# A change to a kernel

A Trainium2 kernel in Tile for eight cores. Each change is traced through the code before it is run; then its result is given, and at the end why.

## The inputs

From the reference program:

~~~python
D_MODEL = 1024
BATCH = 1
SEQ = 512
DEPTH = 2
CHUNK = 64
Q_BLOCK = 128
HEAD_DIM = 64
D_MIX = D_MODEL
A_HEADS = 6
A_LEFT_CHUNKS = 8
A_REL_MAX = 128
A_NUM_REL = CHUNK + A_REL_MAX
B_HEADS = 5
IDX_HEADS = 8
IDX_DIM = 32
TOPK_MAX = 256
C_HEADS = 5
C_Q_RANK = 384
C_KV_RANK = 256
C_NOPE = 64
C_ROPE = 32
C_V = 64
D_FF = 2816
ROPE_THETA = 10000.0
EPS = 1e-6
NEG = -1e30
A_W = A_HEADS * HEAD_DIM
B_W = B_HEADS * HEAD_DIM
C_W = C_HEADS * C_V
IN_SIZES = (A_W, A_W, A_W, B_W, B_W, B_W, IDX_HEADS * IDX_DIM, IDX_DIM, IDX_HEADS,
            C_Q_RANK, C_KV_RANK, C_ROPE)
D_IN = 3 * A_W + 3 * B_W + IDX_HEADS * IDX_DIM + IDX_DIM + IDX_HEADS + C_Q_RANK + C_KV_RANK + C_ROPE
kernel_name = "hybrid_streaming_chunkattn_dsa_mla_macaron"
_drawn_inputs = setup_float32
def setup_float32(seed: int = 0) -> dict:
    key = jax.random.key(0)
    ks = jax.random.split(key, 20)
    f32 = jnp.float32
    def nrm(k, shape, scale):
        return jax.random.normal(k, shape, f32) * scale
    def gain(k, n):
        return 1.0 + 0.02 * jax.random.normal(k, (DEPTH, n), f32)
    return {
        "x": jax.random.normal(ks[0], (BATCH, SEQ, D_MODEL), f32),
        "ffn1_norm": gain(ks[1], D_MODEL),
        "ffn1_w_gate": nrm(ks[2], (DEPTH, D_MODEL, D_FF), D_MODEL ** -0.5),
        "ffn1_w_up": nrm(ks[3], (DEPTH, D_MODEL, D_FF), D_MODEL ** -0.5),
        "ffn1_w_down": nrm(ks[4], (DEPTH, D_FF, D_MODEL), D_FF ** -0.5),
        "mix_norm": gain(ks[5], D_MODEL),
        "w_in": nrm(ks[6], (DEPTH, D_MODEL, D_IN), D_MODEL ** -0.5),
        "a_rel_bias": nrm(ks[7], (DEPTH, A_HEADS, A_NUM_REL), 0.1),
        "c_q_norm": gain(ks[8], C_Q_RANK),
        "c_kv_norm": gain(ks[9], C_KV_RANK),
        "c_w_uq": nrm(ks[10], (DEPTH, C_Q_RANK, C_HEADS * (C_NOPE + C_ROPE)), C_Q_RANK ** -0.5),
        "c_w_ukv": nrm(ks[11], (DEPTH, C_KV_RANK, C_HEADS * (C_NOPE + C_V)), C_KV_RANK ** -0.5),
        "w_out": nrm(ks[12], (DEPTH, D_MIX, D_MODEL), D_MIX ** -0.5),
        "ffn2_norm": gain(ks[13], D_MODEL),
        "ffn2_w_gate": nrm(ks[14], (DEPTH, D_MODEL, D_FF), D_MODEL ** -0.5),
        "ffn2_w_up": nrm(ks[15], (DEPTH, D_MODEL, D_FF), D_MODEL ** -0.5),
        "ffn2_w_down": nrm(ks[16], (DEPTH, D_FF, D_MODEL), D_FF ** -0.5),
        "final_norm": 1.0 + 0.02 * jax.random.normal(ks[17], (D_MODEL,), f32),
    }
def setup_float32(seed=0):
    import zlib
    import numpy as np
    out = dict(_drawn_inputs(seed))
    spreads = {}
    factors = {'ffn1_norm': 3.369,
     'mix_norm': 3.299,
     'a_rel_bias': 5.274,
     'c_q_norm': 8.0,
     'c_kv_norm': 8.0,
     'ffn2_norm': 4.291,
     'final_norm': 2.871}
    for name, (base, spread) in spreads.items():
        noise = np.random.default_rng([zlib.crc32(name.encode()), seed]).standard_normal(out[name].shape)
        drawn = base * np.exp(spread * noise) if base else spread * noise
        out[name] = __import__('jax').numpy.asarray(drawn.astype(out[name].dtype))
    for name, factor in factors.items():
        out[name] = (out[name] * factor).astype(out[name].dtype)
    return out
def setup_inputs():
    return {k: jnp.asarray(v).astype(jnp.bfloat16) for k, v in setup_float32(0).items()}
~~~

## The kernel

This version passes the check below. Parts that the changes do not touch are left out, as marked.

~~~python
import numpy as np
import ml_dtypes
import concourse.bass as bass
from concourse import mybir
F16 = mybir.dt.float16
F32 = mybir.dt.float32
BF = mybir.dt.bfloat16
ACT = mybir.ActivationFunctionType
ALU = mybir.AluOpType
AX = mybir.AxisListType
PSUM = bass.MemoryType.PSUM
G8 = [list(range(8))]
ALL = ("core_a", "core_b", "hbm")
EPS = 1e-6
NSTEP = 19
# ... lines 16 to 24 left out
def _tables():
# ... lines 26 to 61 left out
    t["ch"] = np.eye(128, dtype=np.float32).astype(np.float16)
# ... lines 63 to 71 left out
def kernel(tc, ins, outs):
    nc = tc.nc
    V, S, P, GP = nc.vector, nc.scalar, nc.tensor, nc.gpsimd
    tabs = {k: nc.inline_tensor(v, name="tab_" + k) for k, v in _tables().items()}
    from contextlib import ExitStack
    with ExitStack() as es:
        cpool = es.enter_context(tc.tile_pool(name="const", bufs=1))
        wpool = es.enter_context(tc.tile_pool(name="ffw", bufs=2))
        apool = es.enter_context(tc.tile_pool(name="atw", bufs=1))
        spool = es.enter_context(tc.tile_pool(name="sb", bufs=1))
        tpool = es.enter_context(tc.tile_pool(name="tmp", bufs=1))
        t2pool = es.enter_context(tc.tile_pool(name="tmp2", bufs=2))
        t3pool = es.enter_context(tc.tile_pool(name="tmp3", bufs=3))
        fpool = es.enter_context(tc.tile_pool(name="tmpf", bufs=5))
        ps = es.enter_context(tc.tile_pool(name="ps", bufs=6, space=PSUM))
        pm = es.enter_context(tc.tile_pool(name="pm", bufs=2, space=PSUM))
        def acc():
# ... lines 89 to 94 stand in the diff
        idb, jjb, twob, oneb = (cb[:, i * 128:(i + 1) * 128] for i in range(4))
        msel = cb[:, 512:768]
        X4 = spool.tile([128, 4, 1024], BF, name="b2")
        for h in range(2):
            nc.sync.dma_start(out=X4[:, :, h * 512:(h + 1) * 512], in_=ins["x"][0, :, h * 512:(h + 1) * 512].rearrange("(a p) c -> p a c", p=128))
        gst = cpool.tile([66, 128], BF, name="gst")
        goff = {}
        row = 0
        for nm in ("ffn1_norm", "mix_norm", "ffn2_norm", "c_q_norm", "c_kv_norm", "final_norm"):
            src = ins[nm]
            if nm == "final_norm":
                v = src[:].rearrange("(t p) -> t p", p=128)
            else:
                v = src[:, :].rearrange("l (t p) -> (l t) p", p=128)
            n = v.shape[0]
            S.dma_start(out=gst[row:row + n, :], in_=v)
            goff[nm] = (row, n // 2 if nm != "final_norm" else n)
            row += n
        cf = cpool.tile([128, 448], F32, name="cf")
        GP.dma_start(out=cf[:], in_=tabs["cf"][:, :])
        r64, r32, ii2, onef = cf[:, 0:128], cf[:, 128:256], cf[:, 256:320], cf[:, 320:448]
        idh = cpool.tile([128, 128], F16, name="idh")
# ... lines 117 to 123 left out
        def pump(n, after=None):
# ... lines 125 to 155 left out
        def plan_wo(l):
            wo = apool.tile([128, 8, 1024], BF, name="wo")
# ... lines 158 to 190 left out
        gps = pm.tile([128, 66], BF, name="sm")
# ... lines 192 to 194 left out
        def gain(nm, l):
            r0, n = goff[nm]
            return gains[:, r0 + l * n: r0 + (l + 1) * n]
# ... lines 198 to 201 left out
            tp = ps.tile([128, 512], BF, name="acc")
# ... lines 203 to 206 left out
        xT = spool.tile([128, 8, 64], F32, name="xT")
        def load_residual():
            xps = pm.tile([128, 8, 64], BF, name="sm")
# ... lines 210 to 213 left out
        mhalf = cpool.tile([64, 2], F32, name="mhalf")
        GP.memset(mhalf[:], -0.5)
        mone = cpool.tile([128, 1], F32, name="mone")
        GP.memset(mone[:], -1.0)
        rv = cpool.tile([64, 1], F32, name="rv")
        GP.memset(rv[:], 1.0)
        GR = cpool.tile([128, 8, 64], F32, name="GR")
        sq = cpool.tile([128, 8, 64], F32, name="sq")
        QD = cpool.tile([128, 2, 8, 128], F16, name="QD")
        GP.memset(QD[:], 0.0)
        QI = cpool.tile([128, 2, 8, 64], F16, name="QI")
        GP.memset(QI[:], 0.0)
        XB = cpool.tile([128, 6, 64], F32, name="XB")
        GP.memset(XB[:], 0.0)
# ... lines 228 to 230 left out
        def build_bias():
            bps = pm.tile([96, 2, 12], BF, name="sm")
            for i in range(2):
                P.transpose(bps[:, i, :], brow[:, i * 96:(i + 1) * 96], idb[0:12, 0:12])
            V.tensor_copy(bT[:], bps[:])
            ev = fpool.tile([12, 576], BF, name="f2k")
            for c0, c1 in ((0, 288), (288, 576)):
                p_ = sm()
                for i in range(2):
                    P.matmul(p_[0:12, 0:288], lhsT=bT[:, i, :], rhs=toep[:, i, c0:c1], start=(i == 0), stop=(i == 1))
                V.tensor_copy(ev[:, c0:c1], p_[0:12, 0:288])
            GP.dma_start(out=edr[:, :], in_=ev[:])
        def load_bias(l):
            bt = cpool.tile([128, 3, 512], BF, name="bias")
            base = edr[:, :]
            for t in range(3):
                for g in range(2):
                    hrow = l * 6 + 2 * t + g
                    src = bass.AP(base.tensor, hrow * 576, [[1, 64], [1, 512]])
# ... lines 250 to 256 stand in the diff
        def flat3(v4):
            return v4.rearrange("p r k t -> p r (k t)")
        def exchange(*jobs):
            with tc.collective(replica_groups=G8, shared_outs=[j[0] for j in jobs], sems=len(jobs)) as cc:
                for (o, i, kw), sem in zip(jobs, cc.sems):
                    inc = cc.remote_dma_broadcast_einops(o, i, remote_sem=sem, **kw)
                    cc.wait_inc(sem, inc, acquire=[o])
        def warm(n, after=None):
            p_ = sm()
            if after is not None:
                P.matmul(p_[0:1, 0:1], lhsT=after, rhs=after, start=True, stop=True)
            for _ in range(n):
                P.matmul(p_[:], lhsT=idb, rhs=cb[:, 0:512], start=True, stop=True)
        AG = dict(repeat="R p c -> S p R c")
        state = {}
        def start_norm(precise):
            state["hi"] = tpool.tile([128, 8, 64], F16, name="nhi8")
            state["lo"] = tpool.tile([128, 8, 64], F16, name="nlo8") if precise else None
        def norm_piece(pc):
            a, b_ = pc
            hi, lo = state["hi"], state["lo"]
            if lo is None:
                V.tensor_tensor(hi[:, a:b_, :], xT[:, a:b_, :], GR[:, a:b_, :], op=ALU.mult)
            else:
                xg = fpool.tile([128, b_ - a, 64], F32, name="f2k")
                V.tensor_tensor(xg[:], xT[:, a:b_, :], GR[:, a:b_, :], op=ALU.mult)
                S.copy(hi[:, a:b_, :], xg[:])
                V.tensor_tensor(lo[:, a:b_, :], xg[:], hi[:, a:b_, :], op=ALU.subtract)
            S.activation(sq[:, a:b_, :], xT[:, a:b_, :], ACT.Square)
        def rs_a():
            p_ = sm()
            for k in range(8):
                P.matmul(p_[0:64, 0:1], lhsT=sq[:, k, :], rhs=onef[:, 0:1], start=(k == 0), stop=(k == 7))
            vv = tpool.tile([64, 2], F32, name="nv")
            V.tensor_scalar(vv[:, 0:1], p_[0:64, 0:1], 1.0 / 1024, EPS, op0=ALU.mult, op1=ALU.add)
            V.tensor_scalar(vv[:, 1:2], vv[:, 0:1], rv[:], None, op0=ALU.mult)
            pw_ = tpool.tile([64, 2], F32, name="nrs")
            GP.tensor_tensor(pw_[:], vv[:], mhalf[:], op=ALU.pow)
            V.reciprocal(rv[:], vv[:, 0:1])
            return pw_
        def rs_b(pw_, nxt):
            dr = tpool.tile([64, 2, 64], F32, name="ndr")
            for i in range(2):
                V.tensor_scalar(dr[:, i, :], ii2[0:64, :], pw_[:, i:i + 1], None, op0=ALU.mult)
            p2_ = sm()
            P.matmul(p2_[:, 0:128], lhsT=onef[0:64, :], rhs=dr[:], start=True, stop=True)
            rc = tpool.tile([128, 2, 64], F32, name="rc")
            V.tensor_copy(rc[:], p2_[:, 0:128].rearrange("p (a b) -> p a b", b=64))
            GP.tensor_tensor(GR[:], gain(*nxt).unsqueeze(2).to_broadcast([128, 8, 64]),
                             rc[:, 0, :].unsqueeze(1).to_broadcast([128, 8, 64]), op=ALU.mult)
            return rc
        def ffn(l, which, precise, nxt, nxt_precise, npre=0, mid=None):
            wg, wu, wd = ffw[l, which]
            MS = (128, 128, 96)
# ... lines 311 to 321 left out
            def silu(f):
                M = MS[f]
                CB = CBs[0]
                gs = fpool.tile([128, 512], F32, name="f2k")
                V.tensor_tensor(gs[0:M, :], G[f][0:M, :], CB[0:M], op=ALU.mult)
                th = fpool.tile([128, 512], F32, name="f2k")
                S.activation(th[0:M, :], gs[0:M, :], ACT.Tanh, scale=0.5)
                us = fpool.tile([128, 512], F32, name="f2k")
                V.tensor_tensor(us[0:M, :], U[f][0:M, :], CB[0:M], op=ALU.mult)
                V.scalar_tensor_tensor(gs[0:M, :], th[0:M, :], 1.0, gs[0:M, :], op0=ALU.add, op1=ALU.mult)
                hi = spool.tile([128, 512], F16, name=f"ah{f}")
                if precise:
                    V.tensor_tensor(us[0:M, :], gs[0:M, :], us[0:M, :], op=ALU.mult)
                    S.copy(hi[0:M, :], us[0:M, :])
                    lo = spool.tile([128, 512], F16, name=f"al{f}")
                    V.tensor_tensor(lo[0:M, :], us[0:M, :], hi[0:M, :], op=ALU.subtract)
                    acts.append((hi, lo))
                else:
                    V.tensor_tensor(hi[0:M, :], gs[0:M, :], us[0:M, :], op=ALU.mult)
                    acts.append((hi,))
            def gates(f, ks, i):
                for w, o in ((wg, G[f]), (wu, U[f])):
                    for k in ks:
                        mm = P.matmul(o[0:MS[f], :], lhsT=w[:, k, f * 128:f * 128 + MS[f]], rhs=rhs[i][k],
                                      start=(i == 0 and k == 0), stop=(i == np_ - 1 and k == 7))
                return mm
            for f in range(3):
                G.append(acc())
                U.append(acc())
                if precise:
                    for k in range(8):
# ... lines 353 to 360 stand in the diff
                        load_residual()
                    pw_ = rs_a()
                if f == 1:
                    rc = rs_b(pw_, nxt)
                    CBt = spool.tile([128, 8, 64], F32, name="CB")
                    exchange((CBt[:], rc[:, 1, :], AG))
# ... lines 367 to 372 left out
            yp = [spool.tile([128, 4096], F16, name=f"b{2 + i}") for i in range(np_)]
            yr = [spool.tile([128, 4096], F16, name=f"b{i}") for i in range(np_)]
            ys = {}
            def down(dt, fs):
                if dt not in ys:
                    ys[dt] = acc()
                y = ys[dt]
                for f in fs:
                    for j, a in enumerate(acts[f]):
                        P.matmul(y[:], lhsT=wd[0:MS[f], f, dt * 128:(dt + 1) * 128], rhs=a[0:MS[f], :],
# ... lines 383 to 386 left out
                pc = PC[0] if dt < PC[0][1] else PC[1]
                dst = piece(yp[0], pc)[:, :, dt - pc[0], :]
                if dt % 2 == 0 or precise:
                    S.copy(dst, yv)
                else:
                    V.tensor_copy(dst, yv)
                if precise:
                    V.tensor_tensor(piece(yp[1], pc)[:, :, dt - pc[0], :], yv, dst, op=ALU.subtract)
# ... lines 395 to 404 left out
            for pc in PC:
                y = sm()
                n = 0
                w_ = (pc[1] - pc[0]) * 64
                for i in range(np_):
                    v_ = flat3(piece(yr[i], pc))
                    for r in range(8):
                        P.matmul(y[:, 0:w_], lhsT=idh[:], rhs=v_[:, r, :], start=(n == 0), stop=(n == 8 * np_ - 1))
                        n += 1
                xv = xT[:, pc[0]:pc[1], :].rearrange("p a b -> p (a b)")
                V.scalar_tensor_tensor(xv, y[:, 0:w_], 0.25, xv, op0=ALU.mult, op1=ALU.add)
                norm_piece(pc)
        def attn(l, precise, nxt):
            w, wrep, uqn, uqr, ukn, ukv = attw[l]
            hs = [state["hi"]] + ([state["lo"]] if precise else [])
            nh = len(hs)
            bias = biases[l]
            def proj(out, col):
                n = 0
                for p_ in hs:
                    for k in range(8):
                        P.matmul(out, lhsT=col(w[k]) if not isinstance(col, int) else wrep[:, k, col].rearrange("p a b -> p (a b)"), rhs=p_[:, k, :], start=(n == 0), stop=(n == 8 * nh - 1))
                        n += 1
            def cols(a, n=128):
                return lambda t: t[:, a:a + n]
            def b64(v, n):
                return v.unsqueeze(1).to_broadcast([v.shape[0], n, 64])
            def r64v(p_, n):
                return p_[:, 0:n * 64].rearrange("p (a b) -> p a b", b=64)
            def rot(x, nt, rm, ci):
                p_ = sm()
                P.matmul(p_[:, 0:nt * 64], lhsT=rm, rhs=x, start=True, stop=True)
                t1 = fpool.tile([128, 8, 64], F32, name="f2k")
                GP.tensor_tensor(t1[:, 0:nt, :], x, b64(ropet[:, ci, :], nt), op=ALU.mult)
# ... lines 439 to 450 stand in the diff
                for p_ in hs:
                    for k in range(8):
                        P.matmul(pw[64 * g:64 * g + 64, 0:8], lhsT=p_[:, k, :], rhs=w[k][:, 2400:2408],
                                 start=(n == 0), stop=(n == 8 * nh - 1))
                        n += 1
# ... lines 456 to 464 stand in the diff
            xi = fpool.tile([128, 4, 64], F32, name="f2k")
            V.tensor_tensor(xi[:], r64v(pI, 4), b64(cb_, 4), op=ALU.mult)
            t1, t2 = rot(xi[:], 4, r32, 2)
            cb8 = tpool.tile([128, 64], F32, name="cb8")
            GP.tensor_scalar(cb8[:], cb_, 0.125, None, op0=ALU.mult)
            iw = tpool.tile([128, 4], F32, name="iw")
            V.tensor_copy(iw[0:64, :], pw[0:64, 0:8:2])
            V.tensor_copy(iw[64:128, :], pw[64:128, 1:8:2])
            ri = fpool.tile([128, 4, 64], F32, name="f2k")
            V.tensor_tensor(ri[:], t1[:, 0:4, :], t2[:, 0:4, :], op=ALU.add)
            NI = 2 if precise else 1
            rh = spool.tile([128, 2, 4, 64], F16, name="al0")
            ksrc = spool.tile([128, 3, 64], F16, name="ksrc")
            S.copy(rh[:, 0], ri[:])
            S.copy(ksrc[:, 0:3:2, :], ri[:, 2:4, :])
            if precise:
                V.tensor_tensor(rh[:, 1], ri[:], rh[:, 0], op=ALU.subtract)
# ... lines 482 to 485 left out
            KX = spool.tile([128, 3072], F16, name="b2")
            KI = KX[:, 0:1536].rearrange("p (r a b) -> p r a b", r=8, a=3)
            KR = KI[:, :, 2, :]
            KL = KX[:, 1536:3072].rearrange("p (r b) -> p r b", r=8)
            exchange((KX[:, 0:1536].rearrange("p (r b) -> p r b", r=8), ksrc[:].rearrange("p a b -> p (a b)"), AG))
            for j in range(4):
# ... lines 492 to 501 stand in the diff
                sl = slice(64 * g, 64 * g + 64)
                V.tensor_tensor(QD[sl, 0, 0:3, 64 * g:64 * g + 64], pAv[sl, 0:3, :], b64(cb8[sl], 3), op=ALU.mult)
            vs = spool.tile([64, 1024], F16, name="tok")
            for c0, wc, n_ in ((0, 768, 384), (384, 1792, 320)):
                pv = sm()
                for k in range(8):
                    P.matmul(pv[0:64, 0:n_], lhsT=hs[0][:, k, :], rhs=w[k][:, wc:wc + n_], start=(k == 0), stop=(k == 7))
                S.activation(vs[:, c0:c0 + n_], pv[0:64, 0:n_], ACT.Copy, scale=cv)
            KT = spool.tile([128, 4096], F16, name="b1")
            KTa = KT[:, 0:1536].rearrange("p (r b) -> p r b", r=8)
            KTb = KT[:, 1536:4096].rearrange("p (r b) -> p r b", r=8)
            KTav = KTa.rearrange("p r (t k) -> p r t k", k=64)
            KTbv = KTb.rearrange("p r (t k) -> p r t k", k=64)
# ... lines 515 to 529 stand in the diff
            def dots(p4):
# ... lines 531 to 554 stand in the diff
            rl.append(dots(3))
            wsum(2, rl[2])
            wsum(3, rl[3])
            def bisect():
                sS = spool.tile([64, 512], F32, name="CB")
                rmx = tpool.tile([64, 1], F32, name="rmx")
                lo_ = tpool.tile([64, NSTEP + 1], F32, name="lo_")
                b_ = tpool.tile([64, NSTEP + 1], F32, name="b_")
                g_ = tpool.tile([64, NSTEP + 1], F32, name="g_")
                V.tensor_reduce(rmx[:], pS[0:64, :], axis=AX.X, op=ALU.max)
                V.tensor_reduce(lo_[:, 0:1], pS[0:64, :], axis=AX.X, op=ALU.min)
                V.tensor_tensor(sS[:], pS[0:64, :], maskt[0:64, :], op=ALU.add)
                rng = tpool.tile([64, 1], F32, name="rng")
                V.tensor_tensor(rng[:], rmx[:], lo_[:, 0:1], op=ALU.subtract)
                st = tpool.tile([64, NSTEP + 1], F32, name="steps")
                V.tensor_scalar(st[:], p2[:], rng[:], None, op0=ALU.mult)
                mB = spool.tile([64, 512], BF, name="al1")
                cnt = tpool.tile([64, NSTEP], F32, name="cnt")
# ... lines 573 to 575 left out
                for i in range(NSTEP):
                    base, off = (col(lo_, 0), col(st, 0)) if i == 0 else (col(b_, i), col(g_, i - 1))
                    V.scalar_tensor_tensor(mB[:], sS[:], base, off.to_broadcast([64, 512]), op0=ALU.subtract, op1=ALU.is_ge,
                                           accum_out=col(cnt, i))
                    if i > 0:
                        V.tensor_scalar(col(lo_, i), col(lo_, i - 1), col(g_, i - 1), None, op0=ALU.add)
                    V.tensor_scalar(col(g_, i), col(cnt, i), 127.5, col(st, i), op0=ALU.is_ge, op1=ALU.mult)
                    if i + 1 < NSTEP:
                        V.tensor_scalar(col(b_, i + 1), col(lo_, i), col(st, i + 1), None, op0=ALU.add)
                    yield g_[:, i:i + 1]
                V.tensor_tensor(col(lo_, NSTEP), col(lo_, NSTEP - 1), col(g_, NSTEP - 1), op=ALU.add)
                V.tensor_scalar(mB[:], sS[:], col(lo_, NSTEP), -1e30, op0=ALU.is_lt, op1=ALU.mult)
                got.append(mB)
            gen = bisect()
            got = []
            def bis(n):
                r = None
# ... lines 593 to 627 stand in the diff
            def scores_mm(t, last=True):
                s_ = acc()
                mm = []
                if t < 3:
                    mm.append((jjb, bias[:, t, :]))
                kt = KTav[:, :, t, :] if t < 3 else KTbv[:, :, t - 3, :]
                mm.append((QD[:, 0, t, :], kt))
                if precise and t >= 5:
                    mm.append((QD[:, 1, t, :], kt))
                    mm.append((QD[:, 0, t, :], KLv[:, :, t - 5, :]))
                if t >= 5:
                    mm.append((qr[0:KRR, 2 * t - 10:2 * t - 8, :], KR[0:KRR, :, :]))
                    mm.append((msel[0:1, 0:128] if t == 5 else msel[0:1, 128:256], maskt[0:1, :]))
                for n, (a, b_) in enumerate(mm):
                    mi = P.matmul(s_[:], lhsT=a, rhs=b_, start=(n == 0), stop=(t not in (3, 4, 5) and n == len(mm) - 1))
                banks[t] = s_
                return mi
            def smax(t):
                s_ = banks[t]
                nmx = t3pool.tile([128, 1], F32, name="nmx")
                V.tensor_reduce(nmx[:], s_[:], axis=AX.X, op=ALU.max, negate=True)
                pr = t3pool.tile([128, 512], F16, name="pr")
                den = t3pool.tile([128, 1], F32, name="den")
                S.activation(pr[:], s_[:], ACT.Exp, bias=nmx[:], accum_out=den[:])
                return pr, den
            def diag(pr, den, fast=False):
                rd = t3pool.tile([128, 1], F32, name="rd")
                if fast:
                    V.reciprocal(rd[:], den[:])
                else:
                    GP.tensor_tensor(rd[:], den[:], mone[:], op=ALU.pow)
                dg = t3pool.tile([128, 128], F16, name="dg")
                (V if fast else GP).tensor_scalar(dg[:], idh[:], rd[:], None, op0=ALU.mult)
                return pr, dg
            def transp(pr, dg):
                pt = acc()
                for b_ in range(4):
                    P.matmul(pt[:, b_ * 128:(b_ + 1) * 128], lhsT=pr[:, b_::4], rhs=dg[:], start=True, stop=True)
                pts = t2pool.tile([128, 4, 128], F16, name="pts")
                S.copy(pts[:], pt[:].rearrange("p (a b) -> p a b", b=128))
                return pts
            def values(t, pts):
                po = sm()
                for g in range(2):
                    for b_ in range(4):
                        P.matmul(po[64 * g:64 * g + 64, 0:64], lhsT=VT[:, b_, (2 * t + g) * 64:(2 * t + g + 1) * 64],
                                 rhs=pts[:, b_, 64 * g:64 * g + 64], start=(b_ == 0), stop=(b_ == 3))
                S.copy(oT[:, t, :], po[:, 0:64])
            def cproj(out, nk, col, parts):
                n = 0
                for p_ in parts:
                    for k in range(nk):
                        P.matmul(out, lhsT=col(k), rhs=p_[:, k, :], start=(n == 0), stop=(n == len(parts) * nk - 1))
# ... lines 681 to 687 stand in the diff
            cproj(pK[:, 128:192], 2, hd(ukn, 3, 2), ckv)
            pKv = r64v(pK, 3)
            S.copy(kts[64:128, 5, :], pKv[64:128, 0, :])
            S.copy(kts[:, 6:8, :], pKv[:, 1:3, :])
            if precise:
                klo = spool.tile([128, 3, 64], F16, name="klo")
# ... lines 694 to 707 stand in the diff
                         rhs=ukv[:, k, :].rearrange("p (h c) -> p h c", c=128)[:, :, 64:128], start=(k == 0), stop=(k == 1))
            vc = vs[:, 704:1024]
            S.copy(vc, pv[0:64, 0:320])
            jobs = [(KTb, kts[:, 3:8, :].rearrange("p a b -> p (a b)"), AG)]
            if precise:
                jobs.append((KL, klo[:].rearrange("p a b -> p (a b)"), AG))
                KLv = KL.rearrange("p r (t k) -> p r t k", k=64)
# ... lines 715 to 722 stand in the diff
            cproj(pQ[:, 64:128], 3, hd(uqn, 1, 2), cq)
            cproj(pQ[:, 128:192], 3, hd(uqn, 3, 2), cq)
            for g in range(2):
                sl = slice(64 * g, 64 * g + 64)
# ... lines 727 to 750 stand in the diff
            GP.tensor_tensor(qr[:, 1:6, :], t1[:, 0:5, :], t2[:, 0:5, :], op=ALU.add)
            if precise:
# ... lines 753 to 806 stand in the diff
            for t in (3, 4, 5):
                ss[t] = smax(t)
            for t in (3, 4, 5):
                ds[t] = diag(*ss[t], True)
# ... lines 811 to 834 stand in the diff
            P.transpose(yt[:, k, :], state["hi"][:, k, :], idh[:])
        pw_ = rs_a()
        yo = spool.tile([64, 1024], BF, name="tok")
        S.activation(yo[:], yt[:].rearrange("p a b -> p (a b)"), ACT.Copy, scale=pw_[:, 1:2])
        YO = spool.tile([128, 4, 1024], BF, name="b3")
        exchange((YO[:], yo[:], dict(repeat="R (a b) c -> S (R a) b c", sizes=dict(a=16, b=4))))
        nc.sync.dma_start(out=outs[0][0].rearrange("(p b) c -> p b c", b=4), in_=YO[:])
~~~

## The check

Each version is built for the chip and then run in the instruction-level simulator with its race detector on. The run must end, and the outputs must be finite and agree with the reference within bounds. A version can fail by a data race, a semaphore race, a deadlock, NaN or inf, wrong values, a read of memory that it has not written, or a refusal by the build. The simulator fills memory that was never written with NaN and refuses most reads of bytes that still belong to an earlier tile. Tile gives a tile its slot at its first write; tiles of one tag take their slots in the order in which the code first writes them, while other ready work may be reordered; a deadlock over slots is found when the kernel is built. The race detector takes semaphore waits and drains, with what follows from them, as order. Queue order serves between TensorE's matmuls and transposes, except in the row-tile case below; on another engine it does not order a compute instruction's write after an earlier compute instruction's read, whatever the distance. It also counts as data races, when nothing orders them, two engines on one PSUM bank and 32-partition quadrant, reads included; two matmuls from different row tiles of one tiling mode into one bank and quadrant; and two Pool instructions in which different Q7 cores both read or both write the same 16 partitions, the cores being counted from each operand's start partition. A wait on an engine's compute instruction covers its earlier compute instructions. Most reads of SBUF or PSUM bytes last written under another tensor's name are refused, padding included.

## Change 1, to the kernel above

~~~diff
--- before.py
+++ after.py
@@ -89,6 +89,7 @@
             return ps.tile([128, 512], F32, name="acc")
         def sm():
             return pm.tile([128, 512], F32, name="sm")
+        es.enter_context(tc.manual_schedule(engines={mybir.EngineType.PE, mybir.EngineType.Activation, mybir.EngineType.DVE}))
         pid = nc.sync.partition_id()
         cb = cpool.tile([128, 768], BF, name="cb")
         GP.dma_start(out=cb[:], in_=tabs["cb"][:, :])
@@ -250,7 +251,7 @@
                     S.dma_start(out=bt[g * 64:(g + 1) * 64, t, :], in_=src)
             GP.tensor_tensor(bt[:], bt[:], maskt[:].unsqueeze(1).to_broadcast([128, 3, 512]), op=ALU.add)
             biases[l] = bt
-        PC = ((0, 6), (6, 8))
+        PC = ((0, 5), (5, 8))
         def piece(flat, pc):
             a, b_ = pc
             return flat[:, a * 512:b_ * 512].rearrange("p (r k t) -> p r k t", r=8, t=64)
@@ -353,8 +354,8 @@
                         for i in range(2):
                             mm = gates(f, (k,), i)
                 else:
-                    mm = gates(f, range(0, 6), 0)
-                    mm = gates(f, (6, 7), 0)
+                    mm = gates(f, range(*PC[0]), 0)
+                    mm = gates(f, range(*PC[1]), 0)
                 if f == 0:
                     pump(npre, mm)
                     if precise:
@@ -439,12 +440,13 @@
                 t2 = fpool.tile([128, 8, 64], F32, name="f2k")
                 V.tensor_tensor(t2[:, 0:nt, :], r64v(p_, nt), b64(ropet[:, ci + 1, :], nt), op=ALU.mult)
                 return t1, t2
+            pw_ = rs_a()
             pI = acc()
             proj(pI[:, 0:64], cols(2112))
             proj(pI[:, 64:128], cols(2240))
-            pw_ = rs_a()
             proj(pI[:, 128:192], 0)
             proj(pI[:, 192:256], 1)
+            rc = rs_b(pw_, nxt)
             pw = acc()
             for g in range(2):
                 n = 0
@@ -456,9 +458,6 @@
             kts = spool.tile([128, 8, 64], F16, name="ah0")
             pA = acc()
             for i in (3, 4, 5):
-                proj(pA[:, i * 64:(i + 1) * 64], cols(i * 128))
-            rc = rs_b(pw_, nxt)
-            for i in (0, 1, 2):
                 proj(pA[:, i * 64:(i + 1) * 64], cols(i * 128))
             cv = pw_[:, 1:2]
             cb_ = rc[:, 1, :]
@@ -492,10 +491,13 @@
                 sl = slice(32 * j, 32 * j + 32)
                 for q_ in range(NI):
                     (V if (q_ + j) % 2 else GP).tensor_copy(QI[sl, q_, j::4, :], rh[sl, q_, 0:2, :])
-            DT = F32 if precise else F16
-            Dw = spool.tile([128, 4, 64], DT, name="al2")
+            Dw = spool.tile([128, NI, 4, 64], F16, name="al2")
             for p4 in range(4):
-                V.tensor_scalar(Dw[:, p4, :], ii2, iw[:, p4:p4 + 1], None, op0=ALU.mult)
+                V.tensor_scalar(Dw[:, 0, p4, :], ii2, iw[:, p4:p4 + 1], None, op0=ALU.mult)
+                if precise:
+                    V.scalar_tensor_tensor(Dw[:, 1, p4, :], ii2, iw[:, p4:p4 + 1], Dw[:, 0, p4, :], op0=ALU.mult, op1=ALU.subtract)
+            for i in (0, 1, 2):
+                proj(pA[:, i * 64:(i + 1) * 64], cols(i * 128))
             pAv = r64v(pA, 6)
             V.tensor_tensor(kts[:, 0:3, :], pAv[:, 3:6, :], b64(cb_, 3), op=ALU.mult)
             for g in range(2):
@@ -515,15 +517,6 @@
             VT = spool.tile([128, 4, 1024], F16, name="b0")
             TV = dict(repeat="R (a b) c -> S (R a) b c", sizes=dict(a=16, b=4))
             exchange((KTa, kts[:, 0:3, :].rearrange("p a b -> p (a b)"), AG), (VT[:, :, 0:704], vs[:, 0:704], TV))
-            pC = acc()
-            for i in range(2):
-                proj(pC[:, i * 64:(i + 1) * 64], cols(2792 + i * 128))
-            for i in range(3):
-                proj(pC[:, (2 + i) * 64:(3 + i) * 64], cols(2408 + i * 128))
-            xc = tpool.tile([128, 5, 64], F32, name="xc")
-            V.tensor_tensor(xc[:], r64v(pC, 5), b64(cb_, 5), op=ALU.mult)
-            sqc = fpool.tile([128, 5, 64], F32, name="f2k")
-            S.activation(sqc[:], xc[:], ACT.Square)
             pS = acc()
             pds = []
             terms = [(0, 0), (1, 0), (0, 1)] if precise else [(0, 0)]
@@ -531,24 +524,16 @@
                 pd = acc()
                 for n, (qa, ka) in enumerate(terms):
                     P.matmul(pd[:], lhsT=QI[:, qa, 2 * p4:2 * p4 + 2, :], rhs=KI[:, :, ka, :], start=(n == 0), stop=(n == len(terms) - 1))
-                rlu = fpool.tile([128, 512], DT, name="f2k")
-                S.activation(rlu[:], pd[:], ACT.Relu)
+                rlu = fpool.tile([128, 2, 512], F16, name="f2k")
+                S.activation(rlu[:, 0], pd[:], ACT.Relu)
+                if precise:
+                    V.scalar_tensor_tensor(rlu[:, 1], pd[:], 0.0, rlu[:, 0], op0=ALU.max, op1=ALU.subtract)
                 return rlu
             def wsum(p4, rlu):
-                P.matmul(pS[0:64, :], lhsT=Dw[:, p4, :], rhs=rlu[:], start=(p4 == 0), stop=(p4 == 3))
+                for n, (a, b_) in enumerate(terms):
+                    P.matmul(pS[0:64, :], lhsT=Dw[:, a, p4, :], rhs=rlu[:, b_], start=(p4 == 0 and n == 0),
+                             stop=(p4 == 3 and n == len(terms) - 1))
             rl = [dots(p4) for p4 in range(2)]
-            pn = sm()
-            for j, (a, b_) in enumerate(((0, 2), (2, 5))):
-                for k in range(a, b_):
-                    P.matmul(pn[0:64, j:j + 1], lhsT=sqc[:, k, :], rhs=onef[:, 0:1], start=(k == a), stop=(k == b_ - 1))
-            vc2 = tpool.tile([64, 2], F32, name="vc2")
-            V.tensor_scalar(vc2[:, 0:1], pn[0:64, 0:1], 1.0 / 256, EPS, op0=ALU.mult, op1=ALU.add)
-            V.tensor_scalar(vc2[:, 1:2], pn[0:64, 1:2], 1.0 / 384, EPS, op0=ALU.mult, op1=ALU.add)
-            rs2 = tpool.tile([64, 2], F32, name="rs2")
-            GP.tensor_tensor(rs2[:], vc2[:], mhalf[:], op=ALU.pow)
-            xg = fpool.tile([128, 5, 64], F32, name="f2k")
-            for nm, a, b_ in (("c_kv_norm", 0, 2), ("c_q_norm", 2, 5)):
-                GP.tensor_tensor(xg[:, a:b_, :], xc[:, a:b_, :], gain(nm, l).unsqueeze(2).to_broadcast([128, b_ - a, 64]), op=ALU.mult)
             wsum(0, rl[0])
             rl.append(dots(2))
             wsum(1, rl[1])
@@ -593,35 +578,19 @@
                 for _ in range(n):
                     r = next(gen, None)
                 return r
-            bis(1)
+            bis(2)
+            pC = acc()
+            for i in range(2):
+                proj(pC[:, i * 64:(i + 1) * 64], cols(2792 + i * 128))
+            for i in range(3):
+                proj(pC[:, (2 + i) * 64:(3 + i) * 64], cols(2408 + i * 128))
+            xc = tpool.tile([128, 5, 64], F32, name="xc")
+            V.tensor_tensor(xc[:], r64v(pC, 5), b64(cb_, 5), op=ALU.mult)
+            sqc = fpool.tile([128, 5, 64], F32, name="f2k")
+            S.activation(sqc[:], xc[:], ACT.Square)
             pB = acc()
             for i, (a, n_) in enumerate(((1152, 128), (1280, 128), (1408, 64), (1472, 128), (1600, 128), (1728, 64))):
                 proj(pB[0:n_, i * 64:(i + 1) * 64], cols(a, n_))
-            bis(1)
-            dr2 = tpool.tile([64, 2, 64], F32, name="dr2")
-            for i in range(2):
-                V.tensor_scalar(dr2[:, i, :], ii2[0:64, :], rs2[:, i:i + 1], None, op0=ALU.mult)
-            pb2 = sm()
-            P.matmul(pb2[:, 0:128], lhsT=onef[0:64, :], rhs=dr2[:], start=True, stop=True)
-            ch = tpool.tile([128, 5, 64], F16, name="ch")
-            cl = tpool.tile([128, 5, 64], F16, name="cl") if precise else None
-            for j, (a, b_) in enumerate(((0, 2), (2, 5))):
-                rb = b64(pb2[:, j * 64:j * 64 + 64], b_ - a)
-                if precise:
-                    V.tensor_tensor(xg[:, a:b_, :], xg[:, a:b_, :], rb, op=ALU.mult)
-                    S.copy(ch[:, a:b_, :], xg[:, a:b_, :])
-                    GP.tensor_tensor(cl[:, a:b_, :], xg[:, a:b_, :], ch[:, a:b_, :], op=ALU.subtract)
-                else:
-                    V.tensor_tensor(ch[:, a:b_, :], xg[:, a:b_, :], rb, op=ALU.mult)
-            cparts = [ch] + ([cl] if precise else [])
-            ckv = [c_[:, 0:2, :] for c_ in cparts]
-            cq = [c_[:, 2:5, :] for c_ in cparts]
-            bis(1)
-            pBv = r64v(pB, 6)
-            V.tensor_tensor(XB[:, 0:2, :], pBv[:, 0:2, :], b64(cb8[:], 2), op=ALU.mult)
-            V.tensor_tensor(XB[0:64, 2, :], pBv[0:64, 2, :], cb8[0:64], op=ALU.mult)
-            V.tensor_tensor(XB[:, 3:5, :], pBv[:, 3:5, :], b64(cb_, 2), op=ALU.mult)
-            V.tensor_tensor(XB[0:64, 5, :], pBv[0:64, 5, :], cb_[0:64], op=ALU.mult)
             sc_, pt_ = {}, {}
             oT = spool.tile([128, 8, 64], F16, name="ah1")
             banks = {}
@@ -681,7 +650,53 @@
                         n += 1
             def hd(wt, h0, n_):
                 return lambda k: wt[:, k, h0:h0 + n_, :].rearrange("p h c -> p (h c)")
+            bis(1)
+            pn = sm()
+            for j, (a, b_) in enumerate(((0, 2), (2, 5))):
+                for k in range(a, b_):
+                    P.matmul(pn[0:64, j:j + 1], lhsT=sqc[:, k, :], rhs=onef[:, 0:1], start=(k == a), stop=(k == b_ - 1))
+            vc2 = tpool.tile([64, 2], F32, name="vc2")
+            V.tensor_scalar(vc2[:, 0:1], pn[0:64, 0:1], 1.0 / 256, EPS, op0=ALU.mult, op1=ALU.add)
+            V.tensor_scalar(vc2[:, 1:2], pn[0:64, 1:2], 1.0 / 384, EPS, op0=ALU.mult, op1=ALU.add)
+            rs2 = tpool.tile([64, 2], F32, name="rs2")
+            GP.tensor_tensor(rs2[:], vc2[:], mhalf[:], op=ALU.pow)
+            xg = fpool.tile([128, 5, 64], F32, name="f2k")
+            for nm, a, b_ in (("c_kv_norm", 0, 2), ("c_q_norm", 2, 5)):
+                GP.tensor_tensor(xg[:, a:b_, :], xc[:, a:b_, :], gain(nm, l).unsqueeze(2).to_broadcast([128, b_ - a, 64]), op=ALU.mult)
+            bis(1)
+            pBv = r64v(pB, 6)
+            V.tensor_tensor(XB[:, 0:2, :], pBv[:, 0:2, :], b64(cb8[:], 2), op=ALU.mult)
+            V.tensor_tensor(XB[0:64, 2, :], pBv[0:64, 2, :], cb8[0:64], op=ALU.mult)
+            V.tensor_tensor(XB[:, 3:5, :], pBv[:, 3:5, :], b64(cb_, 2), op=ALU.mult)
+            V.tensor_tensor(XB[0:64, 5, :], pBv[0:64, 5, :], cb_[0:64], op=ALU.mult)
+            t1, t2 = rot(XB[:], 6, r64, 0)
             scores_mm(0)
+            bis(1)
+            dr2 = tpool.tile([64, 2, 64], F32, name="dr2")
+            for i in range(2):
+                V.tensor_scalar(dr2[:, i, :], ii2[0:64, :], rs2[:, i:i + 1], None, op0=ALU.mult)
+            pb2 = sm()
+            P.matmul(pb2[:, 0:128], lhsT=onef[0:64, :], rhs=dr2[:], start=True, stop=True)
+            ch = tpool.tile([128, 5, 64], F16, name="ch")
+            cl = tpool.tile([128, 5, 64], F16, name="cl") if precise else None
+            for j, (a, b_) in enumerate(((0, 2), (2, 5))):
+                rb = b64(pb2[:, j * 64:j * 64 + 64], b_ - a)
+                if precise:
+                    V.tensor_tensor(xg[:, a:b_, :], xg[:, a:b_, :], rb, op=ALU.mult)
+                    S.copy(ch[:, a:b_, :], xg[:, a:b_, :])
+                    GP.tensor_tensor(cl[:, a:b_, :], xg[:, a:b_, :], ch[:, a:b_, :], op=ALU.subtract)
+                else:
+                    V.tensor_tensor(ch[:, a:b_, :], xg[:, a:b_, :], rb, op=ALU.mult)
+            cparts = [ch] + ([cl] if precise else [])
+            ckv = [c_[:, 0:2, :] for c_ in cparts]
+            cq = [c_[:, 2:5, :] for c_ in cparts]
+            sA = smax(0)
+            bis(1)
+            for g in range(2):
+                sl = slice(64 * g, 64 * g + 64)
+                nt = 3 if g == 0 else 2
+                GP.tensor_tensor(kts[sl, 3:3 + nt, :], t1[sl, 3:3 + nt, :], t2[sl, 3:3 + nt, :], op=ALU.add)
+                GP.tensor_tensor(QD[sl, 0, 3:3 + nt, 64 * g:64 * g + 64], t1[sl, 0:nt, :], t2[sl, 0:nt, :], op=ALU.add)
             pK = sm()
             cproj(pK[64:128, 0:64], 2, hd(ukn, 0, 1), ckv)
             cproj(pK[:, 64:128], 2, hd(ukn, 1, 2), ckv)
@@ -694,14 +709,6 @@
                 GP.memset(klo[0:64, 0, :], 0.0)
                 V.tensor_tensor(klo[64:128, 0, :], pKv[64:128, 0, :], kts[64:128, 5, :], op=ALU.subtract)
                 V.tensor_tensor(klo[:, 1:3, :], pKv[:, 1:3, :], kts[:, 6:8, :], op=ALU.subtract)
-            t1, t2 = rot(XB[:], 6, r64, 0)
-            sA = smax(0)
-            bis(1)
-            for g in range(2):
-                sl = slice(64 * g, 64 * g + 64)
-                nt = 3 if g == 0 else 2
-                GP.tensor_tensor(kts[sl, 3:3 + nt, :], t1[sl, 3:3 + nt, :], t2[sl, 3:3 + nt, :], op=ALU.add)
-                GP.tensor_tensor(QD[sl, 0, 3:3 + nt, 64 * g:64 * g + 64], t1[sl, 0:nt, :], t2[sl, 0:nt, :], op=ALU.add)
             pv = sm()
             for k in range(2):
                 P.matmul(pv[0:64, 0:320], lhsT=ckv[0][:, k, :],
@@ -715,8 +722,8 @@
             jobs.append((VT[:, :, 704:1024], vc, TV))
             exchange(*jobs)
             bis(1)
+            scores_mm(1)
             dA = diag(*sA)
-            scores_mm(1)
             sc = 96.0 ** -0.5
             pQ = sm()
             cproj(pQ[64:128, 0:64], 3, hd(uqn, 0, 1), cq)
@@ -727,24 +734,19 @@
                 t0 = 0 if g == 1 else 1
                 src = pQ[sl, t0 * 64:192].rearrange("p (a b) -> p a b", b=64)
                 dst = QD[sl, 0, 5 + t0:8, 64 * g:64 * g + 64]
+                S.activation(dst, src, ACT.Copy, scale=sc)
                 if precise:
-                    qf = fpool.tile([128, 3, 64], F32, name="f2k")
-                    S.activation(qf[sl, t0:3, :], src, ACT.Copy, scale=sc)
-                    GP.tensor_copy(dst, qf[sl, t0:3, :])
-                    GP.tensor_tensor(QD[sl, 1, 5 + t0:8, 64 * g:64 * g + 64], qf[sl, t0:3, :], dst, op=ALU.subtract)
-                else:
-                    S.activation(dst, src, ACT.Copy, scale=sc)
+                    V.scalar_tensor_tensor(QD[sl, 1, 5 + t0:8, 64 * g:64 * g + 64], src, sc, dst, op0=ALU.mult, op1=ALU.subtract)
+            bis(1)
             sB = smax(1)
-            bis(1)
             pR = sm()
             for h in range(5):
                 cproj(pR[:, h * 64:(h + 1) * 64], 3,
                       (lambda h_: lambda k: uqr[:, k, h_].rearrange("p a b -> p (a b)"))(h), cq)
             xr = fpool.tile([128, 5, 64], F32, name="f2k")
             S.activation(xr[:], r64v(pR, 5), ACT.Copy, scale=sc)
-            pA_ = transp(*dA)
+            bis(1)
             t1, t2 = rot(xr[:], 5, r32, 2)
-            bis(1)
             qr = spool.tile([128, 6, 64], F16, name="ah2")
             GP.memset(qr[:, 0, :], 0.0)
             KRR = 96 if precise else 32
@@ -753,54 +755,52 @@
                 rr = fpool.tile([128, 5, 64], F32, name="f2k")
                 GP.tensor_tensor(rr[32:64], t1[32:64, 0:5, :], t2[32:64, 0:5, :], op=ALU.add)
                 GP.tensor_tensor(qr[32:64, 1:6, :], rr[32:64], qr[32:64, 1:6, :], op=ALU.subtract)
+            pA_ = transp(*dA)
             scores_mm(2)
             dB = diag(*sB)
+            values(0, pA_)
             bis(1)
             sC = smax(2)
-            values(0, pA_)
             pB_ = transp(*dB)
             bis(1)
+            dC = diag(*sC)
+            values(1, pB_)
             mi = scores_mm(6)
             plan_wo(l)
             plan_ffn(l, "ffn2")
             pump(10, mi)
-            dC = diag(*sC)
             bis(2)
-            sD = smax(6)
-            values(1, pB_)
             pC_ = transp(*dC)
             scores_mm(7)
-            bis(1)
+            sD = smax(6)
+            values(2, pC_)
             dD = diag(*sD)
             bis(1)
             sE = smax(7)
-            values(2, pC_)
             pD_ = transp(*dD)
-            bis(1)
             dE = diag(*sE)
+            bis(1)
+            for t in (3, 4, 5):
+                scores_mm(t)
             values(6, pD_)
             pE_ = transp(*dE)
+            values(7, pE_)
+            def out_mm(tiles, pc):
+                pO = acc()
+                for dt in range(*pc):
+                    for t in tiles:
+                        P.matmul(pO[:, (dt - pc[0]) * 64:(dt - pc[0] + 1) * 64], lhsT=wo[:, t, dt * 128:(dt + 1) * 128], rhs=oT[:, t, :],
+                                 start=(t == tiles[0]), stop=(t == tiles[-1]))
+                return pO
             wo = attw[l][-1]
-            for t in (3, 4, 5):
-                scores_mm(t)
-            values(7, pE_)
-            def out_proj(tiles, pcs, fn):
-                for pc in pcs:
-                    pO = sm()
-                    for dt in range(*pc):
-                        for t in tiles:
-                            P.matmul(pO[:, (dt - pc[0]) * 64:(dt - pc[0] + 1) * 64], lhsT=wo[:, t, dt * 128:(dt + 1) * 128], rhs=oT[:, t, :],
-                                     start=(t == tiles[0]), stop=(t == tiles[-1]))
-                    xv = xT[:, pc[0]:pc[1], :]
-                    V.tensor_tensor(xv, xv, r64v(pO, pc[1] - pc[0]), op=ALU.add)
-                    fn(pc)
-            out_proj((0, 1, 2, 6, 7), ((0, 8),), lambda pc: None)
+            pO1 = out_mm((0, 1, 2, 6, 7), (0, 8))
             while True:
                 r = bis(1)
                 if r is None:
                     break
                 warm(2, r)
             mB = got[0]
+            V.tensor_tensor(xT[:], xT[:], r64v(pO1, 8), op=ALU.add)
             ss, ds = {}, {}
             for t in (3, 4, 5):
                 P.matmul(banks[t][:], lhsT=idb[0:64, :] if t == 5 else twob[0:64, :], rhs=mB[:], start=False, stop=True)
@@ -811,24 +811,24 @@
                 pts = transp(*ds[t])
                 values(t, pts)
             start_norm(False)
-            out_proj((3, 4, 5), PC, norm_piece)
-        def manual():
-            return tc.manual_schedule(engines={mybir.EngineType.PE, mybir.EngineType.Activation, mybir.EngineType.DVE})
+            for pc in PC:
+                pO = out_mm((3, 4, 5), pc)
+                xv = xT[:, pc[0]:pc[1], :]
+                V.tensor_tensor(xv, xv, r64v(pO, pc[1] - pc[0]), op=ALU.add)
+                norm_piece(pc)
         plan_att(0)
         def mid0():
             build_bias()
             load_bias(0)
         ffn(0, "ffn1", True, ("mix_norm", 0), True, 18, mid0)
         repl_att(0)
-        with manual():
-            attn(0, True, ("ffn2_norm", 0))
+        attn(0, True, ("ffn2_norm", 0))
         plan_ffn(1, "ffn1")
         plan_att(1)
         ffn(0, "ffn2", False, ("ffn1_norm", 1), False, 12)
         ffn(1, "ffn1", False, ("mix_norm", 1), False, 18, lambda: load_bias(1))
         repl_att(1)
-        with manual():
-            attn(1, False, ("ffn2_norm", 1))
+        attn(1, False, ("ffn2_norm", 1))
         ffn(1, "ffn2", False, ("final_norm", 0), False)
         yt = pm.tile([64, 8, 128], F16, name="sm")
         for k in range(8):
~~~

### Trace

1. Hunks in order.
- `manual_schedule` for PE, Activation and DVE is entered on `es`, so it covers the whole kernel. Before, it covered only `attn`.
- `PC` becomes `((0, 5), (5, 8))`. It touches `piece`, `norm_piece`, the FFN reduction and the last projection.
- `gates` uses `range(*PC[0])` and `range(*PC[1])`.
- `rs_a` and `rs_b` move up; `pA` is filled in two parts (3,4,5, then 0,1,2).
- `Dw` becomes F16 hi/lo `[128, NI, 4, 64]`, tag `al2`.
- `pC` moves behind the dots. `rlu` becomes `[128, 2, 512]` F16, tag `f2k`; `wsum` runs over `terms`.
- `pn`, `xg`, `XB` and `ch`/`cl` move after the helper functions; `rot(XB)` and the `kts`/`QD` adds move up, ahead of `pK`.
- The precise `QD[:, 1]` is written by VectorE from PSUM; `qf` goes.
- Softmax, transpose and value steps are reordered. `out_proj` becomes `out_mm`, in tag `acc` instead of `sm`. The two `with manual()` go.

2. Pieces. For `(0, 5)`, `piece` takes columns 0 to 2560 and splits them as r=8, k=5, t=64: 8·5·64 = 2560. For `(5, 8)` it takes 2560 to 4096 = 8·3·64. In `down`, dt=4 gives piece 0 index 4, and dt=5 gives piece 1 index 0. The reduction uses `w_` = 320 and 192, within 512. `norm_piece` covers 0..4 and 5..7, all of `sq`. `gates` covers k = 0..4 and 5..7, with start at 0 and stop at 7. The lines that send the pieces (395 to 404) are left out; the printed uses are all derived from `PC`.

3. Is `pw_` or `rc` read before it exists? `pw_ = rs_a()` now comes first and reads `sq`, complete after the last `norm_piece`. `rc = rs_b(pw_, nxt)` precedes `cb_ = rc[:, 1, :]`. `rs_b` rewrites `GR`, whose earlier readers are the `norm_piece` multiplies; the framework tracks that write after read. Closed.

4. `pA` in two parts. Each 64-column group runs from start to stop before the next begins. By the Trainium skill's PSUM page a start clears the bank's written bits and not its data, so finished groups survive the later starts for i=0,1,2. `pAv` is read only after those. Closed by the position of `pAv = r64v(pA, 6)`.

5. `Dw` and `rlu`. Precise `Dw` is 2·4·64·2 = 1024 bytes, as the F32 form had been; `rlu` is 2·512·2 = 2048 bytes, as before. `scalar_tensor_tensor(Dw[:, 1, ...], ii2, iw, Dw[:, 0, ...])` has SBUF inputs, all starting at partition 0, so it does not meet the quadrant case. The low part of `rlu` has `pd` as its only PSUM input.
Do ScalarE and VectorE read bank `pd` at once? The VectorE instruction needs `rlu[:, 0]`, which the ScalarE Relu wrote, so its read follows. Closed by that data dependency.

6. `wsum` when precise: terms (0,0), (1,0), (0,1) give `Dw` hi·`rlu` hi, lo·hi, hi·lo. Start is at p4=0, n=0; stop at p4=3, n=2. All four p4 accumulate into `pS[0:64]` and no other start falls in that bank. When not precise `NI` is 1, `terms` has one entry, and the unwritten `rlu[:, 1]` is never read. The dropped lo·lo term is about 2^-22 relative.
Can F16 overflow? With gain about 3.3 the projections are a few units, so 32-term dots are tens to hundreds, far below 65504. Closed.

7. `acc` slots (6) in code order, which is now engine order: pI, pw, pA, pd0, pd1, pS, pd2, pd3, pC, pB, s0, s1, pt0, s2, pt1, s6, pt2, s7, pt6, s3, s4, s5, pt7, pO1, pt3, pt4, pt5, pO, pO.
- pd2 is the seventh: pI, pw and pA are already read by `xi`, `iw` and `QD`.
- pC is ninth: pd0 to pd3 are read by the Relus; `pS` by `rmx`, `lo_`, `sS` in `bis(2)`, which precedes it.
- At pO1 the live tiles are s3, s4, s5 and pO1, with pt7 already copied. `transp(3)` comes after `smax` of 3, 4, 5 and the add of pO1.
No first write precedes the reader that must free its slot. Closed.

8. `sm` slots (2): pn is read by `vc2`; the `XB` rot bank by `t2`; then pb2, pK, pv, pQ, pR, the second rot, the po tiles. pb2 needs an older bank than the rot's, and pn is read earlier. pK needs the rot's bank, read by VectorE in `rot`. pv needs pb2, read by `ch`. pQ needs pK, read by `kts` and `klo`. pR needs pv, read by `vc`. Closed.

9. `f2k` slots (5): xi, t1, t2, ri, rlu0, rlu1, rlu2, rlu3, sqc, xg, t1, t2, xr, t1, t2, rr. rlu1 needs xi, consumed by the first rot. xg needs rlu0, consumed by `wsum(0)`. The second t1/t2 pair needs rlu1 and rlu2, consumed before `bisect`. The last t2 needs xg, consumed by `ch`/`cl`. rr needs the `XB` t1, consumed by the `kts`/`QD` adds. Closed.

10. `pr` and `dg` (3 slots), `pts` (2). `smax(6)` is the fourth `pr`; `transp(*dA)` is already issued. `smax(7)` needs `pr` 1, released by `transp(*dB)`. `smax(3..5)` need C, D, E: all transposed. `pC_` is the third `pts` and needs `values(0, ...)`, issued; `pD_` needs `values(1, ...)`, issued; `pE_` needs `values(2, ...)`, issued; `transp` of 3 needs `values(6, ...)`, issued. Closed.

11. Bisection count up to the while loop: 2, then single steps after `hd`, before `XB`, after `scores_mm(0)`, after `sA`, after the exchange, after `QD`, after `xr`, after `values(0)`, after `pB_` = 11, then 2 = 13, after `dD` 14, after `dE` 15. The loop takes 16 to 20, then the None call, which appends `mB`. `got[0]` exists.

12. `QD[:, 1]`: for g=0, t0=1, `src` is `pQ[0:64, 64:192]` as two heads, and `dst` is `QD[0:64, 0, 6:8, 0:64]`; shapes match. g=1 has three heads on both sides. VectorE computes `src*sc - dst` with one PSUM input, after ScalarE wrote `dst`, so the two engines' reads of `pQ` are ordered. `sc` is set above. The off-diagonal blocks stay zero from the memset.

13. Moved reads. `rot(XB)` follows the four `XB` writes; the unwritten halves are zero by `GP.memset(XB[:], 0.0)`. The `kts[sl, 3:3+nt]` adds precede the exchange that reads `kts[:, 3:8]`, and `kts[64:128, 5]` comes from the ScalarE copy. `hs` is still `nhi8` for pC and pB, since `start_norm(False)` is at the end. `wo = attw[l][-1]` is set before the first `out_mm` call and after `plan_wo(l)`.

14. `out_mm`: pO1 uses 8·64 = 512 columns. Each dt group ends before the next starts. The pO1 add precedes the (3,4,5) adds on `xT`. The five `oT` columns are written by `values` earlier in code order.

15. The FFN under program order. G and U take all six `acc` slots for f=0..2; by step 7 every earlier `acc` tile has its readers ahead. `down` then needs slots that `silu` frees. Where `silu` and `down` are called (lines 367 to 372 and 395 to 404) is left out, so a call of `down` ahead of the freeing `silu` can be neither shown nor excluded. `silu` itself takes three `f2k` tiles, all used inside the call. `rs_a`, `rs_b` and the CB exchange are printed before the gates of f=2, which need no CB. `rs_b`'s bank is read at once.

16. Collectives: each core runs the same order, and every exchange's source is produced earlier in code order (`ksrc`, `kts`/`vs`, then `klo`/`vc`) before TensorE meets the first matmul on the result. No circular wait appears.

17. Weighing: no printed line fails. The riskiest new access is the precise `rlu[:, 1]` write, with VectorE reading a bank ScalarE has just read; its input `rlu[:, 0]` closes it. The residue is a slot deadlock in the FFN's unprinted order, now that engines may not overtake, and the piece sends that depend on `PC`. The forecast is a pass.

Verdict before the run: it passes the check (chance of passing: 75 in 100).

### Result

The version passed the check.

## Why change 1 passed

A near version read memory that it had not written, or went out of bounds:

~~~text
concourse.bass_interp.WorkerFailure: Worker process crashed during simulation: 1 (exit code 1), 2 (exit code 1), 3 (exit code 1), 4 (exit code 1), 5 (exit code 1), 6 (exit code 1), 7 (exit code 1), 8 (exit code 1)
Worker 1 raised RuntimeError: Attempt to read data for psum tensor acc_909 (id: 41) accessed memory that's potentially conflicting with
- acc_629 (line 89, id: 34)
(The other workers' errors are in this exception's `raised`, and on stderr.)
~~~

From that version to this one:

~~~diff
--- before.py
+++ after.py
@@ -535,4 +535,5 @@
                              stop=(p4 == 3 and n == len(terms) - 1))
             rl = [dots(p4) for p4 in range(2)]
+            wsum(0, rl[0])
             rl.append(dots(2))
             wsum(1, rl[1])
@@ -663,5 +664,4 @@
             for nm, a, b_ in (("c_kv_norm", 0, 2), ("c_q_norm", 2, 5)):
                 GP.tensor_tensor(xg[:, a:b_, :], xc[:, a:b_, :], gain(nm, l).unsqueeze(2).to_broadcast([128, b_ - a, 64]), op=ALU.mult)
-            wsum(0, rl[0])
             bis(1)
             pBv = r64v(pB, 6)
~~~

The riskiest place is the bank of `pS`. Four `wsum` calls accumulate into it, and only `start=(p4 == 0 and n == 0)` opens the group. In this version `wsum(0, rl[0])` stands right after the first two `dots`, so the starting matmul precedes `wsum(1, rl[1])`, `wsum(2, rl[2])`, `wsum(3, rl[3])` and the reads of `pS[0:64, :]` in `bisect`. TensorE keeps its program order, and every later matmul adds to bytes already written under the name of `pS`.

The near version kept `wsum(0, rl[0])` behind the moved `xg` block. There `wsum(1, rl[1])` was the first write to `pS` and had no start, so it had to add onto what the slot's earlier tile left, where the written bit was set. The message fits: a read for `acc_909` meets bytes of `acc_629`. It does not say which variables these are, but the two versions differ only in the place of `wsum(0, rl[0])`, and the only `acc` tile that this call touches is `pS`.

The deciding rule is in the PSUM page of the Trainium skill: a group's first matmul must start the group, or it accumulates onto old data where the written bit is set. The check adds the refusal of bytes last written under another tensor's name. In the near version the late start would also have overwritten the sums, after `bisect` had begun reading (not run that far).

On a chip. No chip run of this version is shown, and a pass in the simulator leaves that open.

The trace in hindsight. Step 6 decided it: "Start is at p4=0, n=0; stop at p4=3, n=2", which recounts correctly with three `terms`. It did not say that `wsum(0, rl[0])` is issued before `wsum(1, rl[1])`, the order on which that start depends; step 9 only mentions `wsum(0)` as the consumer of `rlu0`. Step 17 instead named the `rlu[:, 1]` write as the riskiest access.

Step 2 and step 15 rested on left-out lines: the piece sends and the order of `silu` and `down`. Step 6's overflow bound was an estimate. For the simulator, the pass settles all three doubts: no slot deadlock, sends consistent with `PC`, and no inf or NaN.

To carry over. When a block around an accumulation is moved, check that the one matmul carrying the start flag is still issued first on its bank, before the other matmuls of the group and before every reader.
